# Smaller split-row tiles for the expert output with the last expert's output path rearranged, a bf16 causal mask, and re-divided weight buffers

A Trainium2 kernel in Tile, reviewed for correctness before it was run.

## The reference

~~~python
import math
import jax
import jax.numpy as jnp
from jax import lax
import numpy as np
D_MODEL = 2048
BATCH = 1
SEQ = 256
DEPTH = 1
CHUNK = 64
Q_BLOCK = 128
EPS = 1e-6
SB_HEADS = 4
HEAD_DIM = 128
SB_WIDTH = SB_HEADS * HEAD_DIM
FOX_HEADS = 4
FOX_WIDTH = FOX_HEADS * HEAD_DIM
SSM_HEAD_DIM = 64
SSM_HEADS = 16
SSM_INNER = SSM_HEADS * SSM_HEAD_DIM
SSM_GROUPS = 2
SSM_STATE = 128
CONV_WIDTH = 4
SSM_CONV_DIM = SSM_INNER + 2 * SSM_GROUPS * SSM_STATE
N_BRANCH = 3
IN_PROJ_SIZES = (SB_WIDTH, SB_WIDTH, SB_WIDTH,
                 FOX_WIDTH, FOX_WIDTH, FOX_WIDTH, FOX_HEADS,
                 SSM_INNER, SSM_CONV_DIM, SSM_HEADS,
                 N_BRANCH * D_MODEL)
IN_PROJ_WIDTH = sum(IN_PROJ_SIZES)
N_EXPERTS = 16
N_EXPERT_GROUPS = 4
EXPERTS_PER_GROUP = N_EXPERTS // N_EXPERT_GROUPS
TOPK_GROUPS = 1
TOP_K = 2
D_FF_EXPERT = 1024
kernel_name = 'hybrid_sb_fox_ssd_moe_encoder'
def rms_norm(x, gain):
    xf = x.astype(jnp.float32)
    y = xf * lax.rsqrt(jnp.mean(xf * xf, axis=-1, keepdims=True) + EPS)
    return (y * gain.astype(jnp.float32)).astype(x.dtype)
def split_heads(u, n_heads):
    b, s, _ = u.shape
    return u.reshape(b, s, n_heads, -1)
def query_blocks(u):
    b, s = u.shape[:2]
    u = u.reshape((b, s // Q_BLOCK, Q_BLOCK) + u.shape[2:])
    return jnp.moveaxis(u, 1, 0)
def merge_query_blocks(u):
    u = jnp.moveaxis(u, 0, 1)
    return u.reshape((u.shape[0], -1) + u.shape[3:])
def stick_breaking_attention(q, k, v):
    s_len, d = q.shape[1], q.shape[-1]
    scale = d ** -0.5
    k_pos = jnp.arange(s_len)
    def block(args):
        q_blk, blk = args
        q_pos = blk * Q_BLOCK + jnp.arange(Q_BLOCK)
        z = jnp.einsum('bqhd,bkhd->bhqk', q_blk, k).astype(jnp.float32) * scale
        past = k_pos[None, :] < q_pos[:, None]
        log_keep = jnp.where(past, jax.nn.log_sigmoid(-z), 0.0)
        suffix = lax.cumsum(log_keep, axis=3, reverse=True)
        between = jnp.concatenate([suffix[..., 1:], jnp.zeros_like(suffix[..., :1])], axis=-1)
        weight = jnp.where(past, jnp.exp(jax.nn.log_sigmoid(z) + between), 0.0)
        return jnp.einsum('bhqk,bkhd->bqhd', weight.astype(v.dtype), v)
    n_blk = s_len // Q_BLOCK
    out = lax.map(block, (query_blocks(q), jnp.arange(n_blk)))
    return merge_query_blocks(out)
def forgetting_attention(q, k, v, log_f):
    s_len, d = q.shape[1], q.shape[-1]
    scale = d ** -0.5
    k_pos = jnp.arange(s_len)
    f_cum = lax.cumsum(log_f.astype(jnp.float32), axis=1)
    f_key = jnp.swapaxes(f_cum, 1, 2)[:, :, None, :]
    def block(args):
        q_blk, fq_blk, blk = args
        q_pos = blk * Q_BLOCK + jnp.arange(Q_BLOCK)
        logits = (jnp.einsum('bqhd,bkhd->bhqk', q_blk, k).astype(jnp.float32) * scale
                  + jnp.swapaxes(fq_blk, 1, 2)[..., None] - f_key)
        mask = k_pos[None, :] <= q_pos[:, None]
        p = jax.nn.softmax(jnp.where(mask, logits, -jnp.inf), axis=-1)
        return jnp.einsum('bhqk,bkhd->bqhd', p.astype(v.dtype), v)
    n_blk = s_len // Q_BLOCK
    out = lax.map(block, (query_blocks(q), query_blocks(f_cum), jnp.arange(n_blk)))
    return merge_query_blocks(out)
def causal_depthwise_conv(u, w, bias):
    width, ch = w.shape
    out = lax.conv_general_dilated(u, w[:, None, :], window_strides=(1,),
                                   padding=[(width - 1, 0)],
                                   dimension_numbers=('NWC', 'WIO', 'NWC'),
                                   feature_group_count=ch)
    return out + bias
def ssd_chunked(x, dt, a, b_mat, c_mat):
    bsz, s_len, n_h, p = x.shape
    g, n = b_mat.shape[-2:]
    hg = n_h // g
    nc = s_len // CHUNK
    xc = (x * dt[..., None]).reshape(bsz, nc, CHUNK, g, hg, p)
    log_a = (dt * a).reshape(bsz, nc, CHUNK, g, hg)
    bc = b_mat.reshape(bsz, nc, CHUNK, g, n)
    cc = c_mat.reshape(bsz, nc, CHUNK, g, n)
    a_cum = lax.cumsum(log_a, axis=2)
    idx = jnp.arange(CHUNK)
    causal = (idx[:, None] >= idx[None, :])[:, :, None, None]
    seg = a_cum[:, :, :, None] - a_cum[:, :, None, :]
    decay = jnp.exp(jnp.where(causal, seg, -jnp.inf))
    cb = jnp.einsum('bclgn,bcsgn->bclsg', cc, bc)
    y_diag = jnp.einsum('bclsg,bclsgh,bcsghp->bclghp', cb, decay, xc)
    to_end = jnp.exp(a_cum[:, :, -1:] - a_cum)
    states = jnp.einsum('bclgn,bclgh,bclghp->bcghpn', bc, to_end, xc)
    chunk_decay = jnp.exp(a_cum[:, :, -1])
    def step(h, inp):
        st, dec = inp
        return h * dec[..., None, None] + st, h
    h0 = jnp.zeros_like(states[:, 0])
    _, h_in = lax.scan(step, h0, (jnp.moveaxis(states, 1, 0), jnp.moveaxis(chunk_decay, 1, 0)))
    h_in = jnp.moveaxis(h_in, 0, 1)
    y_off = jnp.einsum('bclgn,bcghpn,bclgh->bclghp', cc, h_in, jnp.exp(a_cum))
    return (y_diag + y_off).reshape(bsz, s_len, n_h, p)
def mamba2_mixer(z, xbc, dt_raw, conv_w, conv_b, dt_bias, a_log, d_skip, g_norm):
    b, s, _ = z.shape
    xbc = jax.nn.silu(causal_depthwise_conv(xbc, conv_w, conv_b))
    xs, b_mat, c_mat = jnp.split(xbc, [SSM_INNER, SSM_INNER + SSM_GROUPS * SSM_STATE], axis=-1)
    x_h = xs.reshape(b, s, SSM_HEADS, SSM_HEAD_DIM)
    dt = jax.nn.softplus((dt_raw + dt_bias).astype(jnp.float32))
    a = -jnp.exp(a_log.astype(jnp.float32))
    y = ssd_chunked(x_h, dt, a,
                    b_mat.reshape(b, s, SSM_GROUPS, SSM_STATE),
                    c_mat.reshape(b, s, SSM_GROUPS, SSM_STATE))
    y = y + d_skip.astype(jnp.float32)[:, None] * x_h
    y = y.reshape(b, s, SSM_INNER).astype(z.dtype)
    return rms_norm(y * jax.nn.silu(z), g_norm)
def grouped_moe(h, w_router, b_router, w_gate, w_up, w_down):
    b, s, d = h.shape
    t = h.reshape(b * s, d)
    n_tok = t.shape[0]
    affinity = jax.nn.sigmoid((t @ w_router).astype(jnp.float32))
    sel = (affinity + b_router.astype(jnp.float32)).reshape(n_tok, N_EXPERT_GROUPS, EXPERTS_PER_GROUP)
    group_score = lax.top_k(sel, 2)[0].sum(-1)
    _, g_idx = lax.top_k(group_score, TOPK_GROUPS)
    group_mask = jax.nn.one_hot(g_idx, N_EXPERT_GROUPS, dtype=jnp.float32).sum(1) > 0
    masked = jnp.where(group_mask[:, :, None], sel, -jnp.inf).reshape(n_tok, N_EXPERTS)
    _, e_idx = lax.top_k(masked, TOP_K)
    w_sel = jnp.take_along_axis(affinity, e_idx, axis=-1)
    w_sel = w_sel / jnp.sum(w_sel, axis=-1, keepdims=True)
    combine = jnp.sum(jax.nn.one_hot(e_idx, N_EXPERTS, dtype=jnp.float32) * w_sel[..., None], axis=1)
    combine = combine.astype(t.dtype)
    y = jnp.zeros_like(t)
    for e in range(N_EXPERTS):
        act = jax.nn.silu(t @ w_gate[e]) * (t @ w_up[e])
        y = y + combine[:, e:e + 1] * (act @ w_down[e])
    return y.reshape(b, s, d)
def setup_inputs(seed: int = 0) -> dict:
    key = jax.random.key(seed)
    ks = iter(jax.random.split(key, 40))
    L, D, E, F = DEPTH, D_MODEL, N_EXPERTS, D_FF_EXPERT
    def nrm(shape, scale):
        return jax.random.normal(next(ks), shape, jnp.float32) * scale
    x = nrm((BATCH, SEQ, D), 1.0)
    c = nrm((BATCH, D), 1.0)
    w_ada = nrm((L, D, 6 * D), 0.5 * D ** -0.5)
    b_ada = nrm((L, 6 * D), 0.02)
    g_norm_mix = 1.0 + nrm((L, D), 0.02)
    w_in = nrm((L, D, IN_PROJ_WIDTH), D ** -0.5)
    b_fgate = 3.0 + nrm((L, FOX_HEADS), 0.5)
    g_q_fox = 1.0 + nrm((L, HEAD_DIM), 0.02)
    g_k_fox = 1.0 + nrm((L, HEAD_DIM), 0.02)
    conv_w = nrm((L, CONV_WIDTH, SSM_CONV_DIM), CONV_WIDTH ** -0.5)
    conv_b = nrm((L, SSM_CONV_DIM), 0.02)
    dt0 = jnp.exp(jax.random.uniform(next(ks), (L, SSM_HEADS), jnp.float32,
                                     math.log(1e-3), math.log(1e-1)))
    dt_bias = dt0 + jnp.log(-jnp.expm1(-dt0))
    a_log = jnp.log(jax.random.uniform(next(ks), (L, SSM_HEADS), jnp.float32, 1.0, 16.0))
    d_skip = 1.0 + nrm((L, SSM_HEADS), 0.02)
    g_ssm_norm = 1.0 + nrm((L, SSM_INNER), 0.02)
    w_branch_sb = nrm((L, SB_WIDTH, D), SB_WIDTH ** -0.5)
    w_branch_fox = nrm((L, FOX_WIDTH, D), FOX_WIDTH ** -0.5)
    w_branch_ssm = nrm((L, SSM_INNER, D), SSM_INNER ** -0.5)
    w_out = nrm((L, D, D), D ** -0.5)
    g_norm_ffn = 1.0 + nrm((L, D), 0.02)
    w_router = nrm((D, E), D ** -0.5)
    b_router = nrm((E,), 0.01)
    w_e_gate = nrm((L, E, D, F), D ** -0.5)
    w_e_up = nrm((L, E, D, F), D ** -0.5)
    w_e_down = nrm((L, E, F, D), F ** -0.5)
    return {'x': x, 'c': c, 'w_ada': w_ada, 'b_ada': b_ada, 'g_norm_mix': g_norm_mix,
            'w_in': w_in, 'b_fgate': b_fgate, 'g_q_fox': g_q_fox, 'g_k_fox': g_k_fox,
            'conv_w': conv_w, 'conv_b': conv_b, 'dt_bias': dt_bias, 'a_log': a_log,
            'd_skip': d_skip, 'g_ssm_norm': g_ssm_norm, 'w_branch_sb': w_branch_sb,
            'w_branch_fox': w_branch_fox, 'w_branch_ssm': w_branch_ssm, 'w_out': w_out,
            'g_norm_ffn': g_norm_ffn, 'w_router': w_router, 'b_router': b_router,
            'w_e_gate': w_e_gate, 'w_e_up': w_e_up, 'w_e_down': w_e_down}
def reference(x, c, w_ada, b_ada, g_norm_mix, w_in, b_fgate, g_q_fox, g_k_fox,
              conv_w, conv_b, dt_bias, a_log, d_skip, g_ssm_norm, w_branch_sb,
              w_branch_fox, w_branch_ssm, w_out, g_norm_ffn, w_router, b_router,
              w_e_gate, w_e_up, w_e_down):
    b, s, d = x.shape
    offsets = []
    acc = 0
    for size in IN_PROJ_SIZES[:-1]:
        acc += size
        offsets.append(acc)
    cond = jax.nn.silu(c)
    for layer in range(DEPTH):
        mod = (cond @ w_ada[layer] + b_ada[layer])[:, None, :]
        shift_m, scale_m, gate_m, shift_f, scale_f, gate_f = jnp.split(mod, 6, axis=-1)
        h = rms_norm(x, g_norm_mix[layer]) * (1.0 + scale_m) + shift_m
        (sb_q, sb_k, sb_v, fx_q, fx_k, fx_v, fx_f,
         ssm_z, ssm_xbc, ssm_dt, gate_logits) = jnp.split(h @ w_in[layer], offsets, axis=-1)
        o_sb = stick_breaking_attention(split_heads(sb_q, SB_HEADS), split_heads(sb_k, SB_HEADS),
                                        split_heads(sb_v, SB_HEADS)).reshape(b, s, SB_WIDTH)
        log_f = jax.nn.log_sigmoid((fx_f + b_fgate[layer]).astype(jnp.float32))
        o_fox = forgetting_attention(rms_norm(split_heads(fx_q, FOX_HEADS), g_q_fox[layer]),
                                     rms_norm(split_heads(fx_k, FOX_HEADS), g_k_fox[layer]),
                                     split_heads(fx_v, FOX_HEADS), log_f).reshape(b, s, FOX_WIDTH)
        o_ssm = mamba2_mixer(ssm_z, ssm_xbc, ssm_dt, conv_w[layer], conv_b[layer],
                             dt_bias[layer], a_log[layer], d_skip[layer], g_ssm_norm[layer])
        gates = jax.nn.sigmoid(gate_logits).reshape(b, s, N_BRANCH, d)
        merged = (gates[:, :, 0] * (o_sb @ w_branch_sb[layer])
                  + gates[:, :, 1] * (o_fox @ w_branch_fox[layer])
                  + gates[:, :, 2] * (o_ssm @ w_branch_ssm[layer]))
        x = x + gate_m * (merged @ w_out[layer])
        h = rms_norm(x, g_norm_ffn[layer]) * (1.0 + scale_f) + shift_f
        x = x + gate_f * grouped_moe(h, w_router, b_router, w_e_gate[layer],
                                     w_e_up[layer], w_e_down[layer])
    return x
_drawn_inputs = setup_inputs
def setup_inputs(seed=0):
    import zlib
    import numpy as np
    out = dict(_drawn_inputs(seed))
    spreads = {}
    factors = {'g_norm_mix': 6.998,
     'b_fgate': 3.609,
     'g_q_fox': 8.0,
     'g_k_fox': 8.0,
     'conv_b': 27.495,
     'd_skip': 200.0,
     'g_ssm_norm': 33.844,
     'g_norm_ffn': 6.646,
     'b_router': 6.77}
    for name, (base, spread) in spreads.items():
        noise = np.random.default_rng([zlib.crc32(name.encode()), seed]).standard_normal(out[name].shape)
        drawn = base * np.exp(spread * noise) if base else spread * noise
        out[name] = jnp.asarray(drawn.astype(out[name].dtype))
    for name, factor in factors.items():
        out[name] = (out[name] * factor).astype(out[name].dtype)
    return out
~~~

## The kernel before

This version passed the check below.

Parts that the change does not touch are left out, as marked.

~~~python
import math
from contextlib import ExitStack, contextmanager, nullcontext
import concourse.bass as bass
import concourse.tile as tile
from concourse import mybir
from concourse.masks import make_identity
from concourse._compat import with_exitstack
F32 = mybir.dt.float32
F32R = mybir.dt.float32r
BF16 = mybir.dt.bfloat16
U32 = mybir.dt.uint32
I32 = mybir.dt.int32
AF = mybir.ActivationFunctionType
ALU = mybir.AluOpType
AX = mybir.AxisListType
PSUM = bass.MemoryType.PSUM
DRAM = bass.MemoryType.DRAM
P = 128
D = 2048
KD = D // P
S = 256
NT = S // P
EPS = 1e-6
NH = 4
SSM_H = 16
SSM_I = 1024
CONV = 1536
NE = 16
FF = 1024
CAP = 64
C_SBQ, C_SBK, C_SBV = 0, 512, 1024
C_FXQ, C_FXK, C_FXV, C_FXF = 1536, 2048, 2560, 3072
C_Z, C_XBC, C_DT, C_GATE = 3076, 4100, 5636, 5652
SCALE = 128 ** -0.5
NEG = -1.0e30
ADA1 = 1.1
ADA2 = 0.85
NAT = 3
ROT2 = 12
GR = ((0, 4), (4, 8), (8, 16))
MODN = (2, 2, 4, 4, 4)
MODR = (1.0, 1.2)
NRAWC = 1
NRAW2 = 3
NM = 4
NRAWB = 1
NRAW = 6
NIDLE = 34
@with_exitstack
def kernel_body(
    ctx: ExitStack,
    tc: tile.TileContext,
    x, c, w_ada, b_ada, g_norm_mix, w_in, b_fgate, g_q_fox, g_k_fox, conv_w, conv_b,
    dt_bias, a_log, d_skip, g_ssm_norm, w_branch_sb, w_branch_fox, w_branch_ssm, w_out,
    g_norm_ffn, w_router, b_router, w_e_gate, w_e_up, w_e_down, out,
):
    nc = tc.nc
    act, dve, pool, pe, sp = nc.scalar, nc.vector, nc.gpsimd, nc.tensor, nc.sync
    ctx.enter_context(nc.allow_non_contiguous_dma(reason="rows of weight chunks, broadcast rows"))
# ... lines 60 to 63 left out
    def open_pool(**kw):
        st = ctx.enter_context(ExitStack())
        return st, st.enter_context(tc.tile_pool(**kw))
    const = ctx.enter_context(tc.tile_pool(name="const", bufs=1, side="left"))
    wraw = ctx.enter_context(tc.tile_pool(name="wraw", bufs=NRAW, side="left"))
    wspl = ctx.enter_context(tc.tile_pool(name="wspl", bufs=3, side="left"))
    hp, h_pool = open_pool(name="hp", bufs=1, side="right")
    prep, pre = open_pool(name="pre", bufs=1, side="right")
    uip, ui = open_pool(name="uip", bufs=1, side="left")
    ident = const.tile([P, P], F32)
    make_identity(nc, ident)
    ones = const.tile([P, P], F32)
    dve.memset(ones, 1.0)
    def tri(name, op, on, scale=1, width=P, dt=F32, pl=None, bufs=None):
        t = (pl or ui).tile([P, width], dt, name=name, bufs=bufs)
        pool.memset(t, on)
        pool.affine_select(out=t[:, 0:P], in_=t[:, 0:P], pattern=[[scale, P]], compare_op=op,
                           fill=0.0, base=0, channel_multiplier=-scale)
        return t
    gt = tri("gt", ALU.is_gt, 1.0, scale=-1)
    le1 = tri("le1", ALU.is_ge, 1.0, width=2 * P)
    ngt = tri("ngt", ALU.is_gt, -1.0, scale=-1)
    nones = ui.tile([P, P], F32)
    dve.memset(nones, -1.0)
    ogt = ui.tile([P, 2 * P], F32)
    dve.memset(ogt[:, 0:P], 1.0)
    dve.tensor_copy(ogt[:, P:2 * P], gt)
    negm = ui.tile([P, P], F32)
    pool.memset(negm, 0.0)
    pool.affine_select(out=negm, in_=negm, pattern=[[-1, P]], compare_op=ALU.is_ge, fill=NEG,
                       base=0, channel_multiplier=1)
    R_GS, R_CB, R_CW, R_GQ, R_GK = 32, 40, 52, 100, 101
    crow = pre.tile([KD, P], F32)
    sp.dma_start(out=crow, in_=c[0].rearrange("(k p) -> k p", p=P))
    rows = pre.tile([P, 2, P], F32)
    dve.memset(rows, 0.0)
    act.dma_start(out=rows[0:2 * KD, 1, :], in_=b_ada[0, 0:2 * D].rearrange("(k p) -> k p", p=P))
    act.dma_start(out=rows[2 * KD:3 * KD, 1, :], in_=g_norm_mix[0].rearrange("(k p) -> k p", p=P))
    for r0, src in ((R_GS, g_ssm_norm), (R_CB, conv_b),
                    (R_GQ, g_q_fox), (R_GK, g_k_fox)):
        n = src.shape[1] // P
        pool.dma_start(out=rows[r0:r0 + n, 0, :], in_=src[0].rearrange("(k p) -> k p", p=P))
    pool.dma_start(out=rows[R_CW:R_CW + 48, 0, :],
                  in_=conv_w[0].rearrange("w (k p) -> (w k) p", p=P))
    colt = ui.tile([P, 2, P], F32)
    cols = colt[:, 0, :]
    def bcast_row(name, src, n):
        t = const.tile([P, n], F32, name=name)
# ... lines 112 to 118 left out
    iota = const.tile([P, 2 * CAP], F32)
    pool.iota(iota.rearrange("p (a s) -> p a s", s=CAP), pattern=[[0, 2], [1, CAP]], base=1,
              channel_multiplier=0, allow_small_or_imprecise_dtypes=True)
    ecnt = const.tile([P, NE], F32)
    pool.iota(ecnt, pattern=[[-1, NE]], base=NE, channel_multiplier=0,
              allow_small_or_imprecise_dtypes=True)
    id2 = const.tile([P, P], F32)
    for i in range(2):
        dve.tensor_tensor(id2[:, i * CAP:(i + 1) * CAP], ident[:, 0:CAP], ident[:, CAP:P], op=ALU.add)
    modT = const.tile([P, 2, KD], F32)
    badT = colt[:, 1, 0:2 * KD].rearrange("p (v k) -> p v k", k=KD)
    g1T = colt[:, 1, 2 * KD:3 * KD]
    cs = const.tile([P, KD], F32)
    scl_m = const.tile([P, KD], F32)
    dram = ctx.enter_context(tc.tile_pool(name="dram", bufs=1, space=DRAM))
    sumd = dram.tile([4, D], F32)
    rowd = dram.tile([4, D], F32)
# ... lines 136 to 140 left out
    def split_w(raw, n=1024):
        ws = wspl.tile([P, 2, 1024], F32R, name="ws")
        h, l = ws[:, 0, :], ws[:, 1, :]
        lately[0] = act.copy(h[:, 0:n], raw)
        lately[1] = dve.tensor_tensor(l[:, 0:n], raw, h[:, 0:n].bitcast(F32), op=ALU.subtract)
        return h, l
    def split_to(h, l, src):
        act.copy(h, src)
        dve.tensor_tensor(l, src, h.bitcast(F32), op=ALU.subtract)
    def rsqrt(p, name, ms, n):
        v = p.tile([P, n], F32, name=name + "_v")
        rsqrt.first = dve.tensor_scalar(v, ms, EPS, None, op0=ALU.add)
        r = p.tile([P, n], F32, name=name + "_r")
        rsqrt.root = act.activation(r, v, AF.Sqrt)
        dve.reciprocal(r, r)
        u = p.tile([P, n], F32, name=name + "_u")
# ... lines 157 to 162 left out
    RAWNAME = {wspl: "ws"}
    def rotate(pools):
        old, n = rot
        k = n % len(old)
        kept = [pl for pl in old[k:] + old[:k] if pl in pools]
        more = list(pools)
        for pl in kept:
            more.remove(pl)
        rot[:] = [kept + more, 0]
    def raw_tile(pl=None):
# ... lines 173 to 175 left out
        t = pl.tile([P, 2048], F32, name=RAWNAME.get(pl, "wr"))
# ... lines 177 to 187 left out
    def mx():
        pl = mx_pools[nmx[0] % len(mx_pools)]
        nmx[0] += 1
        t = pl.tile([P, 512], F32, name="mx")
        return t
    tr0 = mx()
    pe.transpose(tr0[:, 0:KD], crow, ident[0:KD, 0:KD])
    silu = act.activation(cs, tr0[:, 0:KD], AF.Silu)
    def cols_prep(i):
        ps = mx()
        pe.transpose(ps[:, 0:P], rows[:, i, :], ident)
        dve.tensor_copy(colt[:, i, :], ps[:, 0:P])
    cols_prep(1)
    def ada_cols(c0, cn, acc, pl, behind):
        step = 1024 // cn
        nb, b0 = cn // P, c0 // P
        for k0 in range(0, KD, step):
            t = raw_tile(pl)
# ... lines 206 to 209 left out
            for j in range(step):
                k = k0 + j
                after = behind.get(k)
                with tc.issue_after(after.ins) if after else nullcontext():
                    if k == 0:
                        dve.tensor_scalar(acc, w[:, j], cs[:, k:k + 1], None, op0=ALU.mult)
                    else:
                        dve.scalar_tensor_tensor(acc, w[:, j], cs[:, k:k + 1], acc, op0=ALU.mult,
                                                 op1=ALU.add)
# ... lines 219 to 231 left out
    def ada_rest():
        for v in (2, 4, 3, 5):
            for q in range(2):
                ac = ad.tile([P, 1024], F32, name="acc_r", bufs=2)
# ... lines 236 to 245 left out
                for i in range(2):
                    red = ad.tile([P, 512], F32, name="red")
# ... lines 248 to 251 left out
            mr = ad.tile([KD, 3, P], F32, name="red")
# ... lines 253 to 273 left out
    def mm_tok(ps, xH, xL, kx, wH, wL, first, last, ts=range(NT)):
        for t in ts:
            o = ps[t] if isinstance(ps, list) else ps[:, t, :]
            a, b = xH[:, kx, t * P:(t + 1) * P], xL[:, kx, t * P:(t + 1) * P]
            pe.matmul(o, lhsT=a, rhs=wH, start=first, stop=False)
            pe.matmul(o, lhsT=a, rhs=wL, start=False, stop=False)
            lately[2] = pe.matmul(o, lhsT=b, rhs=wH, start=False, stop=last)
    def mm_ch(ps, nb, xH, xL, kx, wH, wL, first, last):
        for b in range(nb):
            o = ps[:, b, :]
            a, l = wH[:, b * P:(b + 1) * P], wL[:, b * P:(b + 1) * P]
            pe.matmul(o, lhsT=a, rhs=xH[:, kx, :], start=first and b % 2 == 0, stop=False,
                      skip_group_check=True)
            pe.matmul(o, lhsT=a, rhs=xL[:, kx, :], start=False, stop=False, skip_group_check=True)
            pe.matmul(o, lhsT=l, rhs=xH[:, kx, :], start=False, stop=last, skip_group_check=True)
    def as_mode(ps, mode):
        return ps if mode == "tok" else ps.rearrange("p t (b s) -> p (t b) s", s=S)
    def mm_part(pv, mode, raw, k0, nk, xH, xL, kfirst, klast):
        for h0 in range(0, nk, 2):
            wH, wL = split_w(raw[:, h0 * 512:(h0 + 2) * 512])
            for j in range(2):
                k = k0 + h0 + j
                a, l = wH[:, j * 512:(j + 1) * 512], wL[:, j * 512:(j + 1) * 512]
                if mode == "tok":
                    mm_tok(pv, xH, xL, k, a, l, k == kfirst, k == klast)
                else:
                    mm_ch(pv, 4, xH, xL, k, a, l, k == kfirst, k == klast)
    def mm_full(pv, mode, raw, k0, nk, xT, kfirst, klast):
        for j in range(nk):
            k = k0 + j
            w = raw[:, j * 512:(j + 1) * 512]
            if mode == "tok":
                for t in range(NT):
                    pe.matmul(pv[:, t, :], lhsT=xT[:, k, t * P:(t + 1) * P], rhs=w, start=k == kfirst,
                              stop=k == klast)
            else:
                for b in range(4):
                    pe.matmul(pv[:, b, :], lhsT=w[:, b * P:(b + 1) * P], rhs=xT[:, k, :],
                              start=k == kfirst and b % 2 == 0, stop=k == klast, skip_group_check=True)
    def dn_tile(pl):
        t = pl.tile([P, 2, 512], F32, name="dn")
        return t
    def project(view, ks, c0, mode, xH, xL, ada):
        pv = as_mode(dn_tile(dn_pool), mode)
        for k0 in range(ks[0], ks[1], 4):
            nk = min(4, ks[1] - k0)
            raw = load_w(view, k0, nk, c0, 512)
            mm_part(pv, mode, raw, k0, nk, xH, xL, ks[0], ks[1] - 1)
            ada()
        return pv
    hH = h_pool.tile([P, KD, S], F32R)
    hL = h_pool.tile([P, KD, S], F32R)
# ... lines 326 to 328 left out
    U = ui.tile([P, 12, S + 4], F32)
    z = ui.tile([P, NT, SSM_I], F32)
    pool.memset(U[:, :, 0:4], 0.0)
    fqT = fi.tile([P, NH, S], F32)
    fkT = fi.tile([P, NH, S], F32)
    fv = fi.tile([P, NT, 512], F32)
    qT = si.tile([P, NH, S], F32)
    kT = si.tile([P, NH, S], F32)
    v = si.tile([P, NT, 512], F32)
# ... lines 338 to 341 left out
    yT = pre.tile([P, KD, S], F32)
    def evac(dst, pv, g):
        if g == 0:
            act.copy(dst, pv)
        else:
            dve.tensor_tensor(dst, pv, dst, op=ALU.add)
    def modulation():
        k0 = 0
        for n in MODN:
            acc = pre.tile([P, 2, n * P], F32, name="acc", bufs=2)
            yield from ada_cols(k0 * P, n * P, acc, araw if k0 else None,
                                {0: rx_first, 3: dg_last} if k0 == 0 else {})
            dve.scalar_tensor_tensor(scl_m[:, k0:k0 + n], modT[:, 1, k0:k0 + n], 1.0,
                                     g1T[:, k0:k0 + n], op0=ALU.add, op1=ALU.mult)
            for k in range(k0, k0 + n):
                dve.tensor_scalar(yT[:, k, :], yT[:, k, :], scl_m[:, k:k + 1], modT[:, 0, k:k + 1],
                                  op0=ALU.mult, op1=ALU.add)
                split_to(hH[:, k, :], hL[:, k, :], yT[:, k, :])
            k0 += n
            made[0] = k0
    xt = [araw.tile([P, D], F32, name="wr") for _ in range(NT)]
    for t in range(NT):
        sp.dma_start(out=xt[t], in_=x_v[:, t, :])
    msx = pre.tile([P, NT], F32)
    with tc.issue_after(silu.ins):
        for t in range(NT):
            act.activation(yT[:, 8 * t:8 * t + 8, :].rearrange("p k s -> p (k s)"), xt[t],
                           AF.Square, scale=D ** -0.5, accum_out=msx[:, t:t + 1])
    rx = rsqrt(pre, "rx", msx, NT)
    rx_first = rsqrt.first
    dg = U[:, 11, 4:S + 4].rearrange("p (t s) -> p t s", s=P)
    for t in range(NT):
        dg_last = dve.tensor_scalar(dg[:, t, :], ident, rx[:, t:t + 1], None, op0=ALU.mult)
    for k2 in range(KD // 2):
        ps = mx()
        for j in range(2):
            for t in range(NT):
                pe.matmul(ps[:, j * S + t * P:j * S + (t + 1) * P],
                          lhsT=xt[t][:, (2 * k2 + j) * P:(2 * k2 + j + 1) * P], rhs=dg[:, t, :],
                          start=True, stop=True)
        act.copy(yT[:, 2 * k2:2 * k2 + 2, :], ps.rearrange("p (k s) -> p k s", s=S))
    made = [0]
    mods = modulation()
    def first_set(g):
        tiles = [as_mode(dn_tile(pl), m) for pl, (_, m, _) in zip((dn_pool, dn_pool, ea_pool), set_sb)]
        ka, kb = GR[g]
        k0 = ka
        while k0 < kb:
            while made[0] <= k0:
                next(mods, 0)
            n = min(4, min(made[0], kb) - k0)
            for pv, (c0, m, _) in zip(tiles, set_sb):
                raw = load_w(w_in_v, k0, n, c0, 512)
                if g <= NAT:
                    mm_full(pv, m, raw, k0, n, yT, ka, kb - 1)
                else:
                    mm_part(pv, m, raw, k0, n, hH, hL, ka, kb - 1)
            k0 += n
        for pv, (_, _, dst) in zip(tiles, set_sb):
            evac(dst, pv, g)
    def other_set(g, st, ada):
        for c0, m, dst in st:
            evac(dst, project(w_in_v, GR[g], c0, m, hH, hL, ada), g)
    def proj(c0, mode, ada):
        return project(w_in_v, (0, KD), c0, mode, hH, hL, ada)
    mod_step = Every(mods)
    NG = len(GR)
    for g in range(NG - 1):
        first_set(g)
        for st in (set_fx, set_xbc, set_z):
            other_set(g, st, lambda: mod_step(MODR[g]))
    first_set(NG - 1)
    cols_prep(0)
# ... lines 415 to 421 left out
    def out_tiles(n, k):
        op, out_pool = open_pool(name="out" + n, bufs=1, side="right")
        outps.append(op)
        oH[n] = out_pool.tile([P, k, S], F32R, name="oH" + n)
        oL[n] = out_pool.tile([P, k, S], F32R, name="oL" + n)
    out_tiles("sb", 4)
    sbp, sb = open_pool(name="sbp", bufs=1, side="right")
    Z = sb.tile([P, NH, 384], F32)
    sp_ = sb.tile([P, NH, 384], F32)
    ls = sb.tile([P, NH, 384], F32)
# ... lines 432 to 447 left out
    for h in range(NH):
        ps = mx()
        pe.matmul(ps[:, 0:S], lhsT=ngt, rhs=Z[:, h, 0:S], start=True, stop=False)
        pe.matmul(ps[:, P:S], lhsT=nones, rhs=Z[:, h, S:384], start=False, stop=True)
        pe.matmul(ps[:, S:384], lhsT=ngt, rhs=Z[:, h, S:384], start=True, stop=True)
        dve.tensor_tensor(ls[:, h, :], ps[:, 0:384], ls[:, h, :], op=ALU.add)
    act.activation(ls, ls, AF.Exp)
    keep_past(ls)
    def weighted_values(name, wT, vt):
        for h in range(NH):
            ps = mx()
            pe.matmul(ps[:, 0:S], lhsT=vt[:, 0, h * P:(h + 1) * P], rhs=wT[:, h, 0:S],
                      start=True, stop=False)
            pe.matmul(ps[:, P:S], lhsT=vt[:, 1, h * P:(h + 1) * P], rhs=wT[:, h, S:384],
                      start=False, stop=True)
            split_to(oH[name][:, h, :], oL[name][:, h, :], ps[:, 0:S])
    weighted_values("sb", ls, v)
    sbp.close()
    sip.close()
    other_set(NG - 1, set_fx, lambda: ada_step(ADA1))
    out_tiles("fx", 4)
    fxp, fx = open_pool(name="fxp", bufs=1, side="right")
# ... lines 470 to 474 left out
    for g in range(2):
        wH, wL = split_w(wsm[:, g * 8:(g + 1) * 8, :].rearrange("p k n -> p (k n)"))
        for j in range(8):
            k = g * 8 + j
            mm_ch(ps_sm[:, 0:S].rearrange("p (b s) -> p b s", s=S), 1, hH, hL, k,
                  wH[:, j * P:(j + 1) * P], wL[:, j * P:(j + 1) * P], k == 0, k == KD - 1)
    smT = fx.tile([P, S], F32)
    act.copy(smT, ps_sm[:, 0:S])
    ps = mx()
    for t in range(NT):
        pe.transpose(ps[:, t * P:(t + 1) * P], smT[:, t * P:(t + 1) * P], ident)
    pst = ps[:, 0:S].rearrange("p (t n) -> p t n", n=P)
    sm = ui.tile([P, NT, 20], F32)
    smx = ui.tile([P, NT, 20], F32)
    smt = ui.tile([P, NT, 20], F32)
    smu = ui.tile([P, NT, 20], F32)
# ... lines 491 to 506 left out
    lf = ui.tile([P, NT, NH], F32)
    dve.tensor_scalar(lf, sm[:, :, 0:4], -1.0, None, op0=ALU.mult)
    dt_ = sm[:, :, 4:20]
    la = ui.tile([P, NT, SSM_H], F32)
# ... lines 511 to 515 left out
    sq = fx.tile([P, NH, S], F32)
    gqs = const.tile([P, 1], F32)
    dve.tensor_scalar(gqs, cols[:, R_GQ:R_GQ + 1], SCALE, None, op0=ALU.mult)
    msq = fx.tile([P, 16], F32)
    for i, src in enumerate((fqT, fkT)):
        act.activation(sq, src, AF.Square, scale=P ** -0.5)
        for h2 in range(2):
# ... lines 523 to 529 left out
    rq = rsqrt(fx, "rq", msq, 16)
    for i, (src, g) in enumerate(((fqT, gqs), (fkT, cols[:, R_GK:R_GK + 1]))):
        for h2 in range(2):
            ps = mx()
            for j in range(4):
                n = i * 8 + h2 * 4 + j
                pe.matmul(ps[:, j * P:(j + 1) * P], lhsT=rq[:, n:n + 1].to_broadcast([P, P]), rhs=ident,
                          start=True, stop=True)
            sv = src[:, 2 * h2:2 * h2 + 2, :].rearrange("p h s -> p (h s)")
            dve.scalar_tensor_tensor(sv, sv, g, ps, op0=ALU.mult, op1=ALU.mult)
    pT = fx.tile([P, NH, 384], F32)
    fst = fx.tile([P, NH, NT, 3], F32)
    rg0 = fx.tile([P, NH, P], F32)
    rg1 = fx.tile([P, NH, S], F32)
    for h in range(NH):
        act.activation(rg0[:, h, :], gt, AF.Copy, scale=lf[:, 0, h:h + 1])
        act.activation(rg1[:, h, :], ogt, AF.Copy, scale=lf[:, 1, h:h + 1])
    for h in range(NH):
        pr = fx.tile([P, 384], F32, name="pr", bufs=2)
        ps = mx()
        le = le1[:, 0:P]
        pe.matmul(ps[:, 0:P], lhsT=fqT[:, h, 0:P], rhs=fkT[:, h, 0:P], start=True, stop=False)
        pe.matmul(ps[:, 0:P], lhsT=le, rhs=rg0[:, h, :], start=False, stop=False)
        pe.matmul(ps[:, 0:P], lhsT=ident, rhs=negm, start=False, stop=True)
        pe.matmul(ps[:, P:384], lhsT=fqT[:, h, P:S], rhs=fkT[:, h, :], start=True, stop=False)
        pe.matmul(ps[:, P:384], lhsT=le, rhs=rg1[:, h, :], start=False, stop=False)
        pe.matmul(ps[:, P:S], lhsT=ones, rhs=rg0[:, h, :], start=False, stop=False)
        pe.matmul(ps[:, S:384], lhsT=ident, rhs=negm, start=False, stop=True)
        for t, (a, b) in enumerate(((0, P), (P, 384))):
            m = fst[:, h, t, 0:1]
            dve.tensor_reduce(m, ps[:, a:b], axis=AX.X, op=ALU.max, negate=True)
            act.activation(pr[:, a:b], ps[:, a:b], AF.Exp, bias=m, accum_out=fst[:, h, t, 1:2])
            dve.reciprocal(fst[:, h, t, 2:3], fst[:, h, t, 1:2])
            dve.tensor_scalar(pr[:, a:b], pr[:, a:b], fst[:, h, t, 2:3], None, op0=ALU.mult)
        ps2 = mx()
        for a in range(3):
            pe.transpose(ps2[:, a * P:(a + 1) * P], pr[:, a * P:(a + 1) * P], ident)
        act.copy(pT[:, h, :], ps2[:, 0:384])
    weighted_values("fx", pT, fv)
    fxp.close()
    fip.close()
    other_set(NG - 1, set_xbc, lambda: ada_step(ADA1))
    out_tiles("ss", 8)
    smp, ss = open_pool(name="smp", bufs=1, side="right")
    for b in range(12):
        o = ss.tile([P, S], F32, name="cv", bufs=2)
# ... lines 576 to 582 left out
    xs = ss.tile([P, NT, SSM_I], F32)
    xdt = ss.tile([P, NT, SSM_I], F32)
    for t in range(NT):
        for b4 in range(2):
            ps = mx()
            for b in range(4):
                pe.transpose(ps[:, b * P:(b + 1) * P], U[:, b4 * 4 + b, 4 + t * P:4 + (t + 1) * P],
                             ident)
            cl, hl = slice(b4 * 512, (b4 + 1) * 512), slice(b4 * 8, (b4 + 1) * 8)
            for dst, by in ((xdt, dt_[:, t, hl]), (xs, dsk_b[:, hl])):
# ... lines 593 to 595 left out
    cbm = ss.tile([P, 2, 384], F32)
# ... lines 597 to 602 left out
    for c0 in (0, S):
        pool.affine_select(out=cbm[:, :, c0:c0 + P], in_=cbm[:, :, c0:c0 + P],
                           pattern=[[0, 2], [1, P]], compare_op=ALU.is_ge, fill=0.0, base=0,
                           channel_multiplier=-1)
    other_set(NG - 1, set_z, lambda: ada_step(ADA1))
    act.activation(z, z, AF.Silu)
    for h8 in range(2):
        yp = [mx() for _ in range(NT)]
        for hh in range(8):
            h = h8 * 8 + hh
            R = ss.tile([P, 384], F32, name="R", bufs=2)
            act.activation(R[:, 0:S], le1, AF.Copy, scale=la[:, 0, h:h + 1])
            act.activation(R[:, S:384], le1[:, 0:P], AF.Copy, scale=la[:, 1, h:h + 1])
            ps = mx()
            pe.matmul(ps[:, 0:S], lhsT=gt, rhs=R[:, 0:S], start=True, stop=False)
            pe.matmul(ps[:, P:S], lhsT=ones, rhs=R[:, S:384], start=False, stop=True)
            pe.matmul(ps[:, S:384], lhsT=gt, rhs=R[:, S:384], start=True, stop=True)
            M = ss.tile([P, 384], F32, name="M", bufs=3)
# ... lines 621 to 623 left out
            c0, c1 = h * 64, h * 64 + 64
            pe.matmul(yp[0][:, q0:q1], lhsT=M[:, 0:P], rhs=xdt[:, 0, c0:c1], start=True, stop=True)
            pe.matmul(yp[1][:, q0:q1], lhsT=M[:, P:S], rhs=xdt[:, 0, c0:c1], start=True, stop=False)
            pe.matmul(yp[1][:, q0:q1], lhsT=M[:, S:384], rhs=xdt[:, 1, c0:c1], start=False, stop=True)
        for t in range(NT):
            sl = xs[:, t, h8 * 512:(h8 + 1) * 512]
            dve.tensor_tensor(sl, yp[t], sl, op=ALU.add)
            dve.tensor_tensor(sl, sl, z[:, t, h8 * 512:(h8 + 1) * 512], op=ALU.mult)
    msy = ss.tile([P, NT], F32)
# ... lines 633 to 636 left out
    for b2 in range(4):
        ps = mx()
        for j in range(2):
            b = b2 * 2 + j
            for t in range(NT):
                pe.transpose(ps[:, j * S + t * P:j * S + (t + 1) * P], xs[:, t, b * P:(b + 1) * P],
                             ident)
        for j in range(2):
            b = b2 * 2 + j
# ... lines 646 to 656 left out
    def m_tile(shape, dt):
        t = mt_pool.tile(shape, dt, name="m")
# ... lines 659 to 662 left out
    for n in range(4):
        merged = mg.tile([P, NT, 512], F32)
        for i, (name, wb, kb) in enumerate(branches):
            ps = proj(C_GATE + i * D + n * 512, "tok", lambda: ada_step(ADA2))
            sg = mg.tile([P, NT, 512], F32, name="sg")
            act.activation(sg, ps, AF.Sigmoid)
            ps = project(wb[0].rearrange("(k p) n -> p k n", p=P), (0, kb), n * 512, "tok",
                         oH[name], oL[name], lambda: ada_step(ADA2))
            if i == 0:
                dve.tensor_tensor(merged, ps, sg, op=ALU.mult)
            else:
                if i == 1:
                    dve.tensor_tensor(sg, ps, sg, op=ALU.mult)
                else:
                    for t in range(NT):
                        dve.scalar_tensor_tensor(sg[:, t, :], ps[:, t, :], ry[:, t:t + 1], sg[:, t, :],
# ... lines 679 to 700 left out
    x2 = x2_pool.tile([P, NT, D], F32)
    h2p, h2_pool = open_pool(name="h2p", bufs=1, side="right")
    h2 = [h2_pool.tile([P, NT, D], BF16, name=f"h2{i}") for i in range(3)]
    fnp, fn = open_pool(name="fnp", bufs=2, side="right")
    r2 = constb.tile([P, NT], F32, name="r2c")
    ident_b = constb.tile([P, P], BF16)
    pool.tensor_copy(ident_b, ident)
    shT = constb.tile([P, KD], F32)
# ... lines 709 to 711 left out
    shsc = fn.tile([P, 2, KD], F32, bufs=1)
    wr = fn.tile([P, KD, NE], F32, bufs=1)
    act.dma_start(out=wr, in_=w_router.rearrange("(k p) e -> p k e", p=P))
    def router_prep():
        mr = fn.tile([KD, 2, P], F32, name="prep", bufs=1)
# ... lines 717 to 729 left out
        col = fn.tile([NE, P], F32, name="prep", bufs=1)
# ... lines 731 to 734 left out
    wrA = fn.tile([P, KD, NE], F32, bufs=1)
    shr = fn.tile([P, NE], F32, bufs=1)
# ... lines 737 to 745 left out
    mss = fn.tile([P, NT, 4], F32, bufs=1)
    le_b = tri("le_b", ALU.is_ge, 1.0, width=2 * P, dt=BF16, pl=fn, bufs=1)
    warm = fn.tile([P, 1], F32, bufs=1)
    dve.memset(warm, 1.0)
    lgp = mx()
    for n in range(4):
        c0, c1 = n * 512, (n + 1) * 512
        gch = fn.tile([P, 2, 512], F32, bufs=1)
# ... lines 754 to 782 left out
        def h2_first(t):
            vc = fn.tile([P, 512], F32, name="vc", bufs=2)
# ... lines 785 to 793 left out
        for t in range(NT):
            x2T = fn.tile([P, 4, P], F32, bufs=1)
            xc = x2[:, t, c0:c1]
            tmp = fn.tile([P, 512], F32, name="tmp", bufs=2)
# ... lines 798 to 815 left out
    ms2 = fn.tile([P, NT], F32)
# ... lines 817 to 822 left out
    def small(name, *shape, dt=F32, pl=fn):
        t = pl.tile([P] + list(shape), dt, name=name, bufs=1)
        return t
    lgs = fn.tile([NE, S], F32, name="tmp", bufs=2)
# ... lines 827 to 871 left out
    per_t(lambda t: dve.max(out=m8[:, t, :], in_=sc[:, t, :]))
    chosen = per_t(lambda t: dve.tensor_scalar(asg[:, t, :], sc[:, t, :], m8[:, t, 1:2], None,
                                               op0=ALU.is_ge))
    rkp = mx()
    rk = rkp[:, 0:NT * NE].rearrange("p (t e) -> p t e", e=NE)
    le = le_b[:, 0:P]
    pe.matmul(rk[:, 0, :], lhsT=le, rhs=asg[:, 0, :], start=True, stop=True)
    pe.matmul(rk[:, 1, :], lhsT=le, rhs=asg[:, 1, :], start=True, stop=False)
    pe.matmul(rk[:, 1, :], lhsT=le_b[:, P:2 * P], rhs=asg[:, 0, :], start=False, stop=True)
    rank = small("rank", NT, NE, pl=constb)
    dve.tensor_tensor(rank, rk, asg, op=ALU.mult)
    def one_hot(rke):
        O = constb.tile([P, NT, 2 * CAP], BF16, name="O")
# ... lines 885 to 887 left out
    def slot_scale(rke):
        Or = constb.tile([P, NT, CAP], F32, name="Or")
# ... lines 890 to 916 left out
    def gather(O, Or, X, kg=8):
        for g in range(KD // kg):
# ... lines 919 to 928 left out
            if g == 0:
# ... lines 930 to 932 left out
                rB = constb.tile([P, 1, CAP], F32, name="rB")
# ... lines 934 to 941 left out
    def x_tile():
        X = moe.tile([P, KD, CAP], F32, name="X", bufs=2)
        return X
    def scatter(O):
# ... lines 946 to 948 left out
        OT = moe.tile([P, S], F32R, name="OT", bufs=3)
        act.copy(OT, ps[:, 0:S])
        return OT
    def pair(acc, cc, lhs, k, rhs, last):
        for j in range(2):
            lately[2] = pe.matmul(acc[j * CAP:(j + 1) * CAP, cc, :], lhsT=lhs[:, k + j, :], rhs=rhs[j],
                                  start=k == 0, stop=k == last)
    def beside(jobs, k2):
        if k2 in jobs:
            with tc.issue_after(lately[2].ins):
                for job in jobs[k2]:
                    job()
    def unit(lhs, view, nk2, jobs):
        acc = dn_tile(dn_pool)
        for k2 in range(nk2):
            raw = load_e(view(k2))
            for cc in range(2):
                pair(acc, cc, lhs, 2 * k2, [raw[:, j * 1024 + cc * 512:j * 1024 + (cc + 1) * 512]
                                            for j in range(2)], 2 * nk2 - 2)
            beside(jobs, k2)
        return acc
    def hidden(acc):
        raw = moe.tile([P, 1024], F32, name="graw", bufs=1)
        act.copy(raw, acc.rearrange("p a b -> p (a b)"))
        def rest():
            ps = mx()
            for b in range(8):
                pe.matmul(ps[:, b * CAP:(b + 1) * CAP], lhsT=raw[:, b * P:(b + 1) * P], rhs=id2[:, 0:CAP],
                          start=True, stop=True)
            return ps.rearrange("p (k s) -> p k s", s=CAP)
        return rest
    def gate_unit(wg, X, jobs):
        rest = hidden(unit(X, lambda k2: wg[:, k2], 8, jobs))
        sg = moe.tile([P, 8, CAP], F32, name="sgt", bufs=1)
        return sg, lambda: act.activation(sg, rest(), AF.Silu)
    def up_unit(wu, X, sg, jobs):
        rest = hidden(unit(X, lambda k2: wu[:, k2], 8, jobs))
        A = moe.tile([P, 8, CAP], F32, name="A", bufs=1)
        return A, lambda: dve.tensor_tensor(A, rest(), sg, op=ALU.mult)
    def last_up(wu, X, sg, jobs):
        acc = unit(X, lambda k2: wu[:, k2], 8, jobs)
        raw = moe.tile([P, 1024], F32, name="graw", bufs=1)
        A = moe.tile([P, 8, CAP], F32, name="A", bufs=1)
        act.copy(raw[:, 0:512], acc[:, 0, :])
        dve.tensor_copy(raw[:, 512:1024], acc[:, 1, :])
        for h in (0, 4):
            ps = mx()
            for b in range(4):
                pe.matmul(ps[:, b * CAP:(b + 1) * CAP], lhsT=raw[:, (h + b) * P:(h + b + 1) * P],
                          rhs=id2[:, 0:CAP], start=True, stop=True)
            dve.tensor_tensor(A[:, h:h + 4, :], ps[:, 0:4 * CAP].rearrange("p (k s) -> p k s", s=CAP),
                              sg[:, h:h + 4, :], op=ALU.mult)
        return A
    def down_half(wd, A, hf, jobs):
        acc = unit(A, lambda k2: wd[:, k2, :, hf * 1024:(hf + 1) * 1024], 4, jobs)
        y = moe.tile([P, 1024], F32, name="graw", bufs=1)
        dve.tensor_tensor(y, acc.rearrange("p a b -> p (a b)"), late[0][:, hf * 1024:(hf + 1) * 1024],
                          op=ALU.mult)
        yp = late[1].tile([P, 2, 1024], F32R, name="y", bufs=2)
        split_to(yp[:, 0, :], yp[:, 1, :], y)
        return yp
    def combine_part(OT, cme, parts, n, t):
        cl = slice(n * 512, (n + 1) * 512)
        ps = mx()
        for i, y in enumerate(parts):
            pe.matmul(ps, lhsT=OT[:, t * P:(t + 1) * P], rhs=y, start=i == 0, stop=i == len(parts) - 1)
        dve.scalar_tensor_tensor(x2[:, t, cl], ps, cme[:, t, :], x2[:, t, cl], op0=ALU.mult, op1=ALU.add)
    def combine_half(OT, cme, yp, hf):
        for n in range(2):
            for t in range(NT):
                combine_part(OT, cme, [yp[:, i, n * 512:(n + 1) * 512] for i in range(2)], 2 * hf + n, t)
    state = {}
    def prepare(e, kg=8):
        rke = rank[:, :, e:e + 1]
        O, Or = (one_hot(rke), slot_scale(rke)) if e else (O0, Or0)
        state[e] = [x_tile(), None]
        parts = gather(O, Or, state[e][0], kg)
        def matrix():
            state[e][1] = scatter(O)
        return [lambda: next(parts, 0)] * (KD // kg) + [matrix]
    jobs = prepare(0, 4)
    jobs[0]()
    jobs[1]()
    h2_rest(0, late_parts[0])
    with tc.issue_after(slot_scale.last.ins), tc.issue_after(sigm.ins):
        h2_rest(1, late_parts[1])
    sg, sg_job = gate_unit(wg_v[0], state[0][0], {0: [jobs[2]], 1: [jobs[3]], 3: [jobs[4]]})
    held = []
    for e in range(NE):
        X, cme = state[e][0], cmb[:, :, e:e + 1]
        nxt = prepare(e + 1) if e + 1 < NE else []
        first = {1: nxt, 3: held}
        if e == 0:
            first[0] = [sg_job]
        if e == NE - 1:
            A = last_up(wu_v[e], X, sg, first)
            break
        A, A_job = up_unit(wu_v[e], X, sg, first)
        if e == 0:
# ... lines 1048 to 1050 left out
            late.append(lt.tile([P, D], F32, name="gfB"))
            late.append(lt)
            row_bcast(late[0], 3, 0, D)
        sg, sg_job = gate_unit(wg_v[e + 1], state[e + 1][0], {0: [A_job]})
        OT = state[e][1]
        y0 = down_half(wd_v[e], A, 0, {0: [sg_job]})
        y1 = down_half(wd_v[e], A, 1, {2: [lambda: combine_half(OT, cme, y0, 0)]})
        held = [lambda OT=OT, cme=cme, y1=y1: combine_half(OT, cme, y1, 1)]
    OT = state[NE - 1][1]
    wl_v = w_e_down[0, NE - 1].rearrange("(b p) n -> p b n", p=P)
    def give_out(n, parts):
        cl = slice(n * 512, (n + 1) * 512)
        for t in range(NT):
            combine_part(OT if n < 3 else OT.bitcast(F32), cme, parts, n, t)
            act.dma_start(out=out_v[:, t, cl], in_=x2[:, t, cl])
    for n in range(4):
        cl = slice(n * 512, (n + 1) * 512)
        acc = dn_tile(dn_pool)
        for b0 in (0, 4):
            raw = load_e(wl_v[:, b0:b0 + 4, cl], 4)
            for b in (0, 2):
                pair(acc, 0, A, b0 + b, [raw[:, (b + j) * 512:(b + j + 1) * 512] for j in range(2)], 6)
                if n:
                    beside({4: [lambda: give_out(n - 1, parts)]}, b0 + b)
        y = moe.tile([P, 1024], F32, name="graw", bufs=1)[:, 0:512]
        dve.tensor_tensor(y, acc[:, 0, :], late[0][:, cl], op=ALU.mult)
        parts = [y]
        if n < 3:
            yp = late[1].tile([P, 2, 1024], F32R, name="y", bufs=2)
            parts = [yp[:, i, 0:512] for i in range(2)]
            split_to(parts[0], parts[1], y)
    give_out(3, parts)
    with tc.If(nc.values_load(xr_i[0:1, NE:NE + 1], min_val=0, max_val=3) > 0):
        with tc.For_i(0, NE) as ev:
            nr = nc.values_load(xr_i[0:1, bass.ds(ev, 1)], min_val=0, max_val=3)
            rke = moe.tile([P, NT, 1], F32, bufs=1)
            cme = moe.tile([P, NT, 1], F32, bufs=1)
            dve.tensor_copy(rke, rank[:, :, bass.ds(ev, 1)])
            dve.tensor_copy(cme, cmb[:, :, bass.ds(ev, 1)])
            with tc.For_i(0, nr):
                dve.tensor_scalar(rke, rke, -float(CAP), None, op0=ALU.add)
                O, X = one_hot(rke), x_tile()
                OT = scatter(O)
                list(gather(O, slot_scale(rke), X))
                sg, job = gate_unit(wg_v[bass.ds(ev, 1)][0], X, {})
                job()
                A, job = up_unit(wu_v[bass.ds(ev, 1)][0], X, sg, {})
                job()
                for hf in range(2):
                    combine_half(OT, cme, down_half(wd_v[bass.ds(ev, 1)][0], A, hf, {}), hf)
        sp.dma_start(out=out_v, in_=x2)
_INS = ["x", "c", "w_ada", "b_ada", "g_norm_mix", "w_in", "b_fgate", "g_q_fox", "g_k_fox", "conv_w",
# ... lines 1103 to 1105 left out
def kernel(**inputs):
# ... lines 1107 to 1109 left out
    from concourse.bass_utils import run_bass_kernel_spmd as _run
    nc = _bacc.Bacc("TRN2", target_bir_lowering=False, num_devices=1)
    arrays, args = {}, []
    for name in _INS:
        a = _np.ascontiguousarray(inputs[name])
        arrays[f"in_{name}_dram"] = a
        args.append(nc.dram_tensor(f"in_{name}_dram", a.shape, mybir.dt.from_np(a.dtype),
                                   kind="ExternalInput").ap())
    args.append(nc.dram_tensor("out_0_dram", (1, S, D), F32, kind="ExternalOutput").ap())
# ... lines 1119 to 1123 left out
~~~

## The change

The hi/lo split of an expert's down-projection rows is now made in tiles of 512 columns instead of 1024, so two slots take half the space. The weight buffer counts are re-divided (`NRAWC` 2, `NRAW2` 2). The last expert computes its first 1024 output columns through the ordinary `down_half` and only columns 1024 to 2047 in single 512-column steps, and finished columns leave while later ones are computed. The causal mask of the forgetting attention is added with a bf16 identity and a bf16 mask, which is cheaper on TensorE, and the always-true `NAT` branch is removed.

~~~diff
--- before.py
+++ after.py
@@ -34,15 +34,14 @@
 SCALE = 128 ** -0.5
 NEG = -1.0e30
 ADA1 = 1.1
 ADA2 = 0.85
-NAT = 3
 ROT2 = 12
 GR = ((0, 4), (4, 8), (8, 16))
 MODN = (2, 2, 4, 4, 4)
 MODR = (1.0, 1.2)
-NRAWC = 1
-NRAW2 = 3
+NRAWC = 2
+NRAW2 = 2
 NM = 4
 NRAWB = 1
 NRAW = 6
 NIDLE = 34
@@ -87,9 +86,11 @@
     dve.memset(nones, -1.0)
     ogt = ui.tile([P, 2 * P], F32)
     dve.memset(ogt[:, 0:P], 1.0)
     dve.tensor_copy(ogt[:, P:2 * P], gt)
-    negm = ui.tile([P, P], F32)
+    identb = ui.tile([P, P], BF16)
+    dve.tensor_copy(identb, ident)
+    negm = ui.tile([P, P], BF16)
     pool.memset(negm, 0.0)
     pool.affine_select(out=negm, in_=negm, pattern=[[-1, P]], compare_op=ALU.is_ge, fill=NEG,
                        base=0, channel_multiplier=1)
     R_GS, R_CB, R_CW, R_GQ, R_GK = 32, 40, 52, 100, 101
@@ -391,12 +392,9 @@
                 next(mods, 0)
             n = min(4, min(made[0], kb) - k0)
             for pv, (c0, m, _) in zip(tiles, set_sb):
                 raw = load_w(w_in_v, k0, n, c0, 512)
-                if g <= NAT:
-                    mm_full(pv, m, raw, k0, n, yT, ka, kb - 1)
-                else:
-                    mm_part(pv, m, raw, k0, n, hH, hL, ka, kb - 1)
+                mm_full(pv, m, raw, k0, n, yT, ka, kb - 1)
             k0 += n
         for pv, (_, _, dst) in zip(tiles, set_sb):
             evac(dst, pv, g)
     def other_set(g, st, ada):
@@ -549,13 +547,13 @@
         ps = mx()
         le = le1[:, 0:P]
         pe.matmul(ps[:, 0:P], lhsT=fqT[:, h, 0:P], rhs=fkT[:, h, 0:P], start=True, stop=False)
         pe.matmul(ps[:, 0:P], lhsT=le, rhs=rg0[:, h, :], start=False, stop=False)
-        pe.matmul(ps[:, 0:P], lhsT=ident, rhs=negm, start=False, stop=True)
+        pe.matmul(ps[:, 0:P], lhsT=identb, rhs=negm, start=False, stop=True)
         pe.matmul(ps[:, P:384], lhsT=fqT[:, h, P:S], rhs=fkT[:, h, :], start=True, stop=False)
         pe.matmul(ps[:, P:384], lhsT=le, rhs=rg1[:, h, :], start=False, stop=False)
         pe.matmul(ps[:, P:S], lhsT=ones, rhs=rg0[:, h, :], start=False, stop=False)
-        pe.matmul(ps[:, S:384], lhsT=ident, rhs=negm, start=False, stop=True)
+        pe.matmul(ps[:, S:384], lhsT=identb, rhs=negm, start=False, stop=True)
         for t, (a, b) in enumerate(((0, P), (P, 384))):
             m = fst[:, h, t, 0:1]
             dve.tensor_reduce(m, ps[:, a:b], axis=AX.X, op=ALU.max, negate=True)
             act.activation(pr[:, a:b], ps[:, a:b], AF.Exp, bias=m, accum_out=fst[:, h, t, 1:2])
@@ -998,26 +996,28 @@
                           rhs=id2[:, 0:CAP], start=True, stop=True)
             dve.tensor_tensor(A[:, h:h + 4, :], ps[:, 0:4 * CAP].rearrange("p (k s) -> p k s", s=CAP),
                               sg[:, h:h + 4, :], op=ALU.mult)
         return A
+    def rows_split(y):
+        yp = late[1].tile([P, 2, 512], F32R, name="y", bufs=2)
+        split_to(yp[:, 0, :], yp[:, 1, :], y)
+        return [yp[:, 0, :], yp[:, 1, :]]
     def down_half(wd, A, hf, jobs):
         acc = unit(A, lambda k2: wd[:, k2, :, hf * 1024:(hf + 1) * 1024], 4, jobs)
         y = moe.tile([P, 1024], F32, name="graw", bufs=1)
         dve.tensor_tensor(y, acc.rearrange("p a b -> p (a b)"), late[0][:, hf * 1024:(hf + 1) * 1024],
                           op=ALU.mult)
-        yp = late[1].tile([P, 2, 1024], F32R, name="y", bufs=2)
-        split_to(yp[:, 0, :], yp[:, 1, :], y)
-        return yp
+        return [rows_split(y[:, q * 512:(q + 1) * 512]) for q in range(2)]
     def combine_part(OT, cme, parts, n, t):
         cl = slice(n * 512, (n + 1) * 512)
         ps = mx()
         for i, y in enumerate(parts):
             pe.matmul(ps, lhsT=OT[:, t * P:(t + 1) * P], rhs=y, start=i == 0, stop=i == len(parts) - 1)
         dve.scalar_tensor_tensor(x2[:, t, cl], ps, cme[:, t, :], x2[:, t, cl], op0=ALU.mult, op1=ALU.add)
-    def combine_half(OT, cme, yp, hf):
+    def combine_half(OT, cme, ys, hf):
         for n in range(2):
             for t in range(NT):
-                combine_part(OT, cme, [yp[:, i, n * 512:(n + 1) * 512] for i in range(2)], 2 * hf + n, t)
+                combine_part(OT, cme, ys[n], 2 * hf + n, t)
     state = {}
     def prepare(e, kg=8):
         rke = rank[:, :, e:e + 1]
         O, Or = (one_hot(rke), slot_scale(rke)) if e else (O0, Or0)
@@ -1062,25 +1062,21 @@
         cl = slice(n * 512, (n + 1) * 512)
         for t in range(NT):
             combine_part(OT if n < 3 else OT.bitcast(F32), cme, parts, n, t)
             act.dma_start(out=out_v[:, t, cl], in_=x2[:, t, cl])
-    for n in range(4):
+    done = list(enumerate(down_half(wd_v[NE - 1], A, 0, {})))
+    for n in (2, 3):
         cl = slice(n * 512, (n + 1) * 512)
         acc = dn_tile(dn_pool)
         for b0 in (0, 4):
             raw = load_e(wl_v[:, b0:b0 + 4, cl], 4)
             for b in (0, 2):
                 pair(acc, 0, A, b0 + b, [raw[:, (b + j) * 512:(b + j + 1) * 512] for j in range(2)], 6)
-                if n:
-                    beside({4: [lambda: give_out(n - 1, parts)]}, b0 + b)
+                beside({4: [lambda: [give_out(*d) for d in done]]}, b0 + b)
         y = moe.tile([P, 1024], F32, name="graw", bufs=1)[:, 0:512]
         dve.tensor_tensor(y, acc[:, 0, :], late[0][:, cl], op=ALU.mult)
-        parts = [y]
-        if n < 3:
-            yp = late[1].tile([P, 2, 1024], F32R, name="y", bufs=2)
-            parts = [yp[:, i, 0:512] for i in range(2)]
-            split_to(parts[0], parts[1], y)
-    give_out(3, parts)
+        done = [(n, [y] if n == 3 else rows_split(y))]
+    give_out(*done[0])
     with tc.If(nc.values_load(xr_i[0:1, NE:NE + 1], min_val=0, max_val=3) > 0):
         with tc.For_i(0, NE) as ev:
             nr = nc.values_load(xr_i[0:1, bass.ds(ev, 1)], min_val=0, max_val=3)
             rke = moe.tile([P, NT, 1], F32, bufs=1)
~~~

## The check

The check is the build for the chip, then a run in the instruction-level simulator with its race detector on. The run must end, and the outputs must be finite and agree with the reference within bounds. The ways it can end:

A. it passes
B. a data race: two accesses to the same memory (SBUF, PSUM or DRAM) that nothing orders, a PSUM bank conflict among them
C. a semaphore race: a wait that different increments can meet, or an increment or clear that is not ordered with a wait and can change what the wait sees
D. deadlock or hang: instructions wait on each other for ever, whether the build finds the cycle, the simulator stops, or the run times out
E. NaN or inf turns up in an output or on the way
F. wrong values: finite, but they differ from the reference by more than the check allows
G. a read of memory that was never written or still holds another tile's data, or an access out of bounds
H. the build refuses the kernel: no space, an operand or instruction that the hardware rules do not allow, or a check of the builder such as low-precision accumulation
I. the chip stops the program with an error

## The review, before the run

**Slots of `y`.** `late[1].tile([P, 2, 512], F32R, name="y", bufs=2)` is now taken twice per `down_half`, so one half fills both slots. Each half therefore needs all readers of the previous half to come earlier in the code, unless the scheduler can pull those readers forward.
- `y1` after `y0`: `combine_half(OT, cme, y0, 0)` is a job at `k2 == 2` inside the `unit` of `y1`. It precedes the `rows_split` calls that follow `acc`.
- The next expert's `y0` after `y1`: `held` runs at `k2 == 3` of `up_unit`, or of `last_up` for expert 15. Both have eight trips, so the job is reached before the next `down_half`.
- Tail: `down_half(wd_v[NE - 1], A, 0, {})` takes both slots for columns 0 and 1. The job at `b0 + b == 4` of `n == 2` reads both, and only then does `rows_split` for `n == 2` take a slot. That tile is read at `n == 3`. Column 3 uses plain `y`.
- Overflow loop: each `down_half` is followed at once by its `combine_half`.

No reader of an old tile stands behind the writer of its successor, so no slot cycle appears.

**`graw`, one slot.** In `down_half`, `y` is read only by the two splits in the same call. `sg_job` reads the gate's `graw` at `k2 == 0`, before `y` is allocated. In the tail, `last_up` finishes its reads, then `down_half`, `n == 2` and `n == 3` follow in order. `give_out(*done[0])` reads the last `y` before anything replaces it.

**Indices of the tail.**
- `done` starts as `[(0, [hi, lo]), (1, [hi, lo])]`. `beside` runs its lambda at once, so `done` still holds the older columns.
- All four column blocks go through `give_out` exactly once: 0 and 1 at `n == 2`, 2 at `n == 3`, and 3 at the end.
- `ys[n]` pairs with `2 * hf + n`, so the column mapping is unchanged.
- `A` from `last_up` has the same block order as from `up_unit`, so `wd_v` suits it.
- The gate slice `late[0][:, 0:1024]` matches `hf = 0`.
- Operand types agree: F32R `OT` with F32R parts for `n < 3`, and `OT.bitcast(F32)` with F32 `y` for `n == 3`.

**PSUM.** Two `give_out` calls now take four `mx` tiles in one job. Each is a closed group read by its own `scalar_tensor_tensor`, so they rotate as `combine_half` does. `acc` is allocated one unit after another, as before.

**bf16 mask.** Both operands of the mask matmul are bf16. The product goes into the same fp32 PSUM group with `start=False`, and the Trainium skill's PSUM page makes accumulation depend on the written bits, not on the input dtype. The value -1e30 is finite in bf16. Zero times it is zero, and every row keeps its diagonal, so the maximum stays finite and masked terms become exp(-1e30) = 0. A bf16 `memset` plus `affine_select` on Pool already exists for `le_b`. `negm` and `identb` take 256 bytes each per partition, together what the fp32 `negm` took.

**`NAT`.** `g` is at most 2 and `NAT` was 3, so `mm_full` was always chosen. The branch removal changes nothing.

**Space, the least trusted place.** The pools sized by `NRAWC` and `NRAW2` are opened in lines not shown. One raw tile is 8 KiB per partition. If the `NRAW2` buffers make way for `lt`, the numbers fit:
- Before: 3 × 8 = 24 KiB against `gfB` 8 plus `y` 2 × 8 = 24 KiB.
- After: 2 × 8 = 16 KiB against 8 plus 2 × 4 = 16 KiB.

The 8 KiB freed then pays for the second `NRAWC` buffer, and the sum of the two counts stays 4. If the `NRAWC` pool opens in an earlier, fuller phase, the build could run out. A remaining use of `NAT`, or of `negm` beside an fp32 operand, in hidden lines would also stop the build.

**Numerics.** Columns 0 to 2 of the last expert still use the hi/lo pair, and column 3 still uses F32. Nothing loses precision.

Chances: A 82%, B 2%, C 1%, D 4%, E 1%, F 2%, G 1%, H 6%, I 1%.

Forecast: A

## The result

The version passed the check. It also gave the right result on a Trainium2 chip.

## Why

The version built, passed in the simulator and was right on a chip. No variant with a part removed was run, so the slips below are marked "not run".

**The two `y` slots.** A `down_half` now makes two tiles of tag `y`, against `bufs=2`. One half fills the tag, so the first split of the next half needs a slot that a tile of the half before it has given up. In code order all readers of the earlier half come first:
- Columns of `y0` are read by `{2: [lambda: combine_half(OT, cme, y0, 0)]}`, a job inside the `unit` of `y1`. The splits of `y1` come after that `unit` returns.
- Columns of `y1` are read by `held`, placed at `first = {1: nxt, 3: held}`. That runs inside `up_unit` or `last_up`, ahead of the next expert's `down_half`.
- In the tail, the job at `b0 + b == 4` of `n == 2` reads columns 0 and 1. Only afterwards does `rows_split(y)` ask for a third tile.

With `bufs=1` the second split of a half would be the waiter, earlier in the code. The holder would be the first column's tile, whose readers in `combine_half` stand later. Whether the scheduler could pull those readers forward is not shown (not run).

**`done` as a moving list.** `beside` calls its job while the loop trip is still in progress, and `done = [(n, ...)]` is assigned at the end of the trip. So `n == 2` gives out columns 0 and 1, `n == 3` gives out column 2, and `give_out(*done[0])` gives out column 3. Each block of `x2` receives the last expert's term once. Had the call been put off until after the reassignment at `n == 2`, columns 0 and 1 would have been lost from the output (not run).

**Two weight views for one expert.** Columns 0 to 1023 come through `wd_v[NE - 1]`, the rest through `wl_v`. Both are multiplied with the `A` of `last_up`. Its block `h + b` is made from `raw[:, (h + b) * P:(h + b + 1) * P]`, the same order that `hidden` gives the other experts, which already use `wd_v`. The gate slice for `hf = 0` is `late[0][:, 0:1024]`.

**Operand types.** For `n < 3`, `OT` and the parts are F32R. For `n == 3`, `OT.bitcast(F32)` meets the F32 `y`. The test `[y] if n == 3 else rows_split(y)` agrees with `OT if n < 3`. Had the two tests disagreed, an F32 operand would have met an F32R one (not run).

**The bf16 mask.** `identb` and `negm` were changed together, and both matmuls that used `negm` now take `identb`. They add to an open fp32 group with `start=False`. The fill `NEG` is finite in bf16, so zeros of the identity times `NEG` stay zero. The diagonal is kept, so each row's maximum is a real logit. A fill of minus infinity would have made zero times infinity, which is NaN (not run).

**The removed branch.** `GR` has three entries, so `g` is 0 to 2 and `g <= NAT` with `NAT = 3` always held.

**Space.** A `y` tile went from 8 to 4 KiB per partition, so the two slots free 8 KiB, the size of one raw tile. The build shows that the new counts fit. The pools sized by `NRAWC` and `NRAW2` are opened in lines left out, so which phase the freed space serves is an inference.

Also unsettled: whether the overflow loop under `tc.If` ran with the checked inputs. Its changed calls are ordered in code, since each `down_half` is the argument of its `combine_half`.

## On a chip

This version was also run on a Trainium2 chip and gave the right result. The check counts a PSUM bank conflict as a data race, and none was reported. The Trainium skill's PSUM page says that where two engines meet in one PSUM bank and quadrant the chip neither arbitrates nor stalls but raises an error, and that colliding reads return wrong data.

## The review in hindsight

The forecast of A was right. The deciding step was the walk over the `y` slots: "one half fills both slots. Each half therefore needs all readers of the previous half to come earlier in the code, unless the scheduler can pull those readers forward." It then named the reader for each handover: the job at `k2 == 2`, `held` at `k2 == 3`, and the tail job at `b0 + b == 4`. That settles the order for the tag whose tiles per half doubled.

The second useful step was to count the column blocks through `done` and find each given out once, which closes the chief way to a wrong value.

The review put least trust in the pool sizes and gave H 6%. Its numbers, 24 KiB against 24 KiB before and 16 KiB against 16 KiB after, made a fit likely, and the build shows that the new counts fit. Its account of which pool makes way for `lt` stayed a supposition and was worded as one.

One small gap: it did not say whether the overflow loop runs for the checked inputs.

## What to carry to other kernels

When a tile is cut into smaller ones under the same tag, count again how many are live at once, and for each handover find the last reader of the old tile and the first writer of the new one in code order. When work is passed on through a variable that a later trip reassigns, write out which value each call sees and check that every output block is produced exactly once. When one operand of an F32 matmul changes to bf16, as the mask did here, follow every use of it to see that its partner changed too.
